# A change to a kernel

A Trainium2 kernel in raw Bass. Each change is traced through the code before it is run; then its result is given, and at the end why.

## The inputs

From the reference program:

~~~python
D_MODEL = 2048
BATCH = 1
SEQ = 256
DEPTH = 1
CHUNK = 64
MIX_WIDTH = D_MODEL
CONV_CH = MIX_WIDTH // 2
SSM_CH = MIX_WIDTH - CONV_CH
CONV_WIDTH = 31
SSM_GROUP_WIDTH = 16
SSM_GROUPS = SSM_CH // SSM_GROUP_WIDTH
SSM_STATE = 64
IN_COLS = 2 * CONV_CH + 2 * SSM_CH
N_GROUPS = 4
EXPERTS_PER_GROUP = 8
TOP_K = 2
D_EXPERT = 512
EPS = 1e-6
kernel_name = 'hymba_conformer_s5_hmoe_trunk'
~~~

The reference program's inputs, by name, type and shape:

~~~text
x: float32 [1, 256, 2048]
c: float32 [1, 2048]
w_ada: float32 [1, 2048, 12288]
b_ada: float32 [1, 12288]
norm1_g: float32 [1, 2048]
w_in: float32 [1, 2048, 4096]
conv_w: float32 [1, 31, 1024]
conv_b: float32 [1, 1024]
conv_ln_g: float32 [1, 1024]
conv_ln_b: float32 [1, 1024]
ssm_a_re: float32 [1, 64, 64]
ssm_a_im: float32 [1, 64, 64]
ssm_b_re: float32 [1, 64, 64, 16]
ssm_b_im: float32 [1, 64, 64, 16]
ssm_c_re: float32 [1, 64, 16, 64]
ssm_c_im: float32 [1, 64, 16, 64]
ssm_d: float32 [1, 1024]
ssm_log_dt: float32 [1, 64]
out_norm_conv_g: float32 [1, 1024]
out_norm_ssm_g: float32 [1, 1024]
w_out: float32 [1, 2048, 2048]
norm2_g: float32 [1, 2048]
router_group_w: float32 [1, 2048, 4]
router_group_b: float32 [1, 4]
router_expert_w: float32 [1, 4, 2048, 8]
router_expert_b: float32 [1, 4, 8]
exp_w_gate: float32 [1, 4, 8, 2048, 512]
exp_w_up: float32 [1, 4, 8, 2048, 512]
exp_w_down: float32 [1, 4, 8, 512, 2048]
final_norm_g: float32 [2048]
~~~

## The kernel

This version passes the check below. Parts that the changes do not touch are left out, as marked.

~~~python
import math
from contextlib import ExitStack
import concourse.bass as bass
from concourse import mybir
ALU = mybir.AluOpType
ACT = mybir.ActivationFunctionType
AX = mybir.AxisListType
F32 = mybir.dt.float32
I32 = mybir.dt.int32
U32 = mybir.dt.uint32
P = 128
D = 2048
T = 256
TT = T // P
KD = D // P
CH = 1024
CT_ = CH // P
TAPS = 31
PAD = TAPS - 1
G, HG, S = 64, 16, 64
PAIRS = G // 2
QUADS = PAIRS // 4
HALF = T // 2
NG, NE, F = 4, 8, 512
EXP = NG * NE
SLOTS = 64
HALF_SLOTS = SLOTS // TT
BE = 4
NB = EXP // BE
JOBS = (T // SLOTS) * NB
N = 512
EPS = 1e-6
MAGIC = 1.5 * 2.0 ** 23
TWO_PI_DOWN = 6.283185
PI_DOWN = 3.1415925
C1 = 6.28125
C2 = 0.0019350051879882812
C3 = 2 * math.pi - C1 - C2
RING = 12
UNIT = 2048
A_UNITS, B_UNITS, C_UNITS, D_UNITS = 36, 76, 32, 48
D_BASE = A_UNITS + B_UNITS + C_UNITS
assert D_BASE % RING == 0 and D_UNITS % RING == 0
A_LIST = [("scale", 0, i) for i in range(4)] + [("shift", 0, i) for i in range(4)]
for _b in range(3):
    A_LIST += [("scale", _b + 1, 0), ("scale", _b + 1, 1), ("u", _b, 0), ("scale", _b + 1, 2), ("scale", _b + 1, 3)]
    A_LIST += [("shift", _b + 1, i) for i in range(4)]
A_LIST += [("u", 3, 0)]
assert len(A_LIST) == A_UNITS
U_BANKS = [2, 3]
CHUNKS = [(1536, "gate", 4), (512, "value", 0), (1024, "gate", 0), (0, "value", 0), (2560, "u", 4),
          (3072, "out_gate", 0), (3584, "out_gate", 4)]
VALUE_1, VALUE_0, U_1 = 1, 3, 4
ADA_PARTS = [2, 3, 4, 5]
STEPS_B = 28
def ada_in_step(g):
    if g < 12:
        return 0
    return 1 if g < 16 else 3 if g < 20 else 4
ADA_FIRST = [sum(ada_in_step(x) for x in range(g)) for g in range(STEPS_B + 1)]
PART_END = [next(g for g in range(STEPS_B) if ADA_FIRST[g + 1] >= KD * (n + 1)) for n in range(3)]
DRIVE_AT = [1, 4, 11, 19, 60, 65, 70, 78]
READ_AT = [10, 17, 23, 29, 68, 73, 81, 86]
SUM_AT = [63, 74, 82]
def side_jobs(slot):
    return [("read", q) for q in range(QUADS) if READ_AT[q] == slot] + \
        [("drive", q) for q in range(QUADS) if DRIVE_AT[q] == slot] + \
        [("sum", n) for n in range(3) if SUM_AT[n] == slot]
def reads_before(slot):
    return sum(x < slot for x in READ_AT)
def sums_before(slot):
    return sum(x < slot for x in SUM_AT)
def stored_before(chunk, b):
    return 2 + 2 * (chunk - 1) + b + 1 if chunk else 0
JOB_LOADS = [(stage, pr, u2, x) for pr in range(2) for stage in range(2) for u2 in range(2) for x in range(2)] + \
    [(2, pr, u2, x) for pr in range(2) for u2 in range(2) for x in range(2)]
RING_PAIRS = RING // 2
assert len(JOB_LOADS) == D_UNITS // 2 and len(JOB_LOADS) % RING_PAIRS == 0
STEPS = [(pr, stage, u) for pr in range(2) for stage in range(2) for u in range(4)]
def trunk(nc, a, out):
    ctx = ExitStack()
    with ctx:
        def sb(name, shape, dt=F32):
            return ctx.enter_context(nc.sbuf_tensor(name, shape, dt))
        def sem(name):
            return ctx.enter_context(nc.semaphore(name))
        ring = sb("ring", [P, RING, UNIT])
        KB = 256
        arena = sb("arena", [P, 122 * KB])
        def at(kb, words, parts=P):
            o = int(kb * KB)
            return arena[0:parts, o:o + words]
        hT = at(0, 16 * KB).rearrange("p (k t) -> p k t", k=KD)
        cosT = at(16, 16 * KB).rearrange("p (q t) -> p q t", q=PAIRS)
        sinT = at(32, 16 * KB).rearrange("p (q t) -> p q t", q=PAIRS)
        uT = at(48, 8 * KB).rearrange("p (c t) -> p c t", c=CT_)
        zT = at(56, CT_ * (PAD + T)).rearrange("p (c t) -> p c t", c=CT_)
        rot = at(66, 32 * KB).rearrange("p (b w r t) -> p b w r t", b=2, w=2, r=4)
        driveT = at(98, 8 * KB).rearrange("p (c q s) -> p c q s", c=2, q=QUADS)
        readT = at(106, 8 * KB).rearrange("p (c q s) -> p c q s", c=2, q=QUADS)
        vals = at(114, 4 * KB).rearrange("p (c t) -> p c t", c=4)
        sgT = at(32, 8 * KB).rearrange("p (c t) -> p c t", c=CT_)
        xr = at(66, 16 * KB).rearrange("p (t d) -> p t d", t=TT)
        bst = at(82, 16 * KB, 32).rearrange("p (c s) -> p c s", c=2)
        cst = at(48, 4 * KB).rearrange("p (n s) -> p n s", n=16)
        cexp = at(70, 8 * KB).rearrange("p (n g s) -> p n g s", n=16, g=2)
        cwst = at(98, 4 * KB, TAPS + 1)
        vst = at(63, P, 88)
        prm = at(52, 18 * P, 32).rearrange("p (n s) -> p n s", n=18)
        btmp = at(102, 4 * KB).rearrange("p (n f) -> p n f", n=2)
        bdiag = at(114, 8 * KB).rearrange("p (c r g h) -> p c r g h", c=2, r=PAIRS, g=2)
        conv = at(16, 8 * KB).rearrange("p (c t) -> p c t", c=CT_)
        sq = at(56, 8 * KB).rearrange("p (c t) -> p c t", c=CT_)
        stat = at(114, 2 * T).rearrange("p (n t) -> p n t", n=2)
        mean_w = at(116, P)
        csum = at(117, T)
        x1sq = at(24, N)
        x1T = at(0, 16 * KB).rearrange("p (k t) -> p k t", k=KD)
        x1 = at(66, 16 * KB).rearrange("p (t d) -> p t d", t=TT)
        gate1 = at(82, 8 * KB)
        gtmp = at(90, 4 * KB).rearrange("p (b n) -> p b n", b=2)
        xT = at(16, 16 * KB).rearrange("p (k t) -> p k t", k=KD)
        x1p = at(32, 16 * KB).rearrange("p (t k q) -> p t k q", t=TT, k=KD)
        acc = x1
        yexp = [at(kb, 8 * KB).rearrange("p (n c) -> p n c", n=4) for kb in (48, 4)]
        silu = at(56, 2 * KB)
        hid = at(58, 2 * KB)
        hidT = [at(kb, 2 * KB).rearrange("p (j s) -> p j s", j=4) for kb in (60, 12)]
        onehot = at(63, KB)
        pick = at(62, KB)
        wpick = at(64, KB)
        junk = at(2, 2 * KB)
        wpickT = at(90, KB).rearrange("p (r q) -> p r q", r=2)
        EXTRA = [at(kb, 2 * UNIT) for kb in (98, 0)]
        gate2 = at(98, 8 * KB)
        fgain = at(106, 8 * KB)
        ident = sb("ident", [P, P])
        iota = sb("iota", [P, SLOTS])
        ccol = sb("ccol", [P, KD])
        modc = at(64.5, 3 * KD)
        g1, shift_bias, scale_bias = (modc[:, i * KD:(i + 1) * KD] for i in range(3))
        g2 = sb("g2", [P, KD])
        mod = sb("mod", [P, 6, KD])
        bada = sb("bada", [P, 4, KD])
# ... lines 145 to 162 left out
        def small(shape, dt_=F32, parts=P):
            words = math.prod(shape)
            v = arena[0:parts, place[0]:place[0] + words]
            place[0] += words
            if dt_ != F32:
                v = v.bitcast(dt_)
            if len(shape) == 2:
                v = v.rearrange("p (a b) -> p a b", a=shape[0])
            if len(shape) == 3:
                v = v.rearrange("p (a b c) -> p a b c", a=shape[0], b=shape[1])
            return v
        before = small([P])
# ... lines 175 to 206 left out
        ps = ctx.enter_context(nc.psum_tensor("ps", [P, 8, N], F32))
        ab_dram = nc.dram_tensor("scale_shift_scratch", [2, D], F32, kind="Internal").ap()
        gate_dram = nc.dram_tensor("gate_scratch", [2, D], F32, kind="Internal").ap()
# ... lines 210 to 266 left out
        side_done = sem("side_bank_done")
        side_stored = sem("side_bank_stored")
        pads_ready = sem("conv_pads_ready")
        drive_done = sem("drive_done")
# ... lines 271 to 277 left out
        sums = sem("sums_done")
        sum_kept = sem("sums_kept")
# ... lines 280 to 349 left out
        def col(v):
            return v.rearrange("(p k) -> p k", k=KD)
        B_LIST = []
# ... lines 353 to 357 left out
        C_ORDER = [(n, q) for n in range(3) for q in (0, 1)] + [(n, q) for n in range(3) for q in (2, 3)] \
            + [(3, q) for q in range(4)]
        C_LIST = []
# ... lines 361 to 365 left out
        C_BASE = A_UNITS + B_UNITS
        OUT_AT = [C_BASE + C_LIST.index(("out", m)) for m in range(16)]
        GATE2_AT = [C_BASE + C_LIST.index(("gate2", i)) for i in range(KD)]
        CONSUMED = C_BASE + 16
        def consumed_by(n):
            return n + 1 - sum(x < n for x in GATE2_AT)
        OUT_BANKS = [(0, 1), (4, 5), (2, 3), (0, 1)]
        LAST_LOADS = (22, 23)
        SUM_BANKS, LAST_SUM_BANKS = (6, 4), (6, 0)
        HELD = len(EXTRA)
        def load_pair(load, first):
            return load if first and load < RING_PAIRS else (load - HELD) % RING_PAIRS
        def load_place(load, first):
            if first and RING_PAIRS <= load < RING_PAIRS + HELD:
                return EXTRA[load - RING_PAIRS]
            p2 = load_pair(load, first)
            return ring[:, 2 * p2:2 * p2 + 2, :].rearrange("p a n -> p (a n)")
        def job_unit(m, x, first):
            q, half = divmod(m, 2)
            return load_place(2 * q + x, first)[:, half * UNIT:(half + 1) * UNIT]
        def load_count(load, first):
            before_job = D_BASE // RING
            return 16 * (before_job + 1 + (load if first and load < RING_PAIRS else load - HELD) // RING_PAIRS)
        def units_gone(load):
            return CONSUMED + 4 * (load // 2) + 3 + load % 2
        block = ctx.enter_context(nc.Block())
        @block.sync
        def _(sp):
# ... lines 394 to 396 left out
            def slot_free(n):
                last = n - RING
                if last in GATE2_AT:
                    i = GATE2_AT.index(last)
                    if i < KD - 1:
                        sp.wait_ge(rolled, i + 2)
                    else:
                        sp.wait_ge(gate2_summed, 1)
                elif last >= 0:
                    sp.wait_ge(consumed, consumed_by(last))
            def start(n, dst, src):
                slot_free(n)
                sp.dma_start(dst, src).then_inc(landed[n % RING], 16)
# ... lines 410 to 468 left out
            def last_units(j, e0):
                sp.wait_ge(consumed, j * D_UNITS + units_gone(LAST_LOADS[-1] - RING_PAIRS))
                for half in range(2):
                    for load in LAST_LOADS:
                        stage, pr, u2, x = JOB_LOADS[load]
                        e = e0 + (2 * pr + x)
                        src = w_down[bass.ds(e, 1), u2 * 2 * P:(u2 + 1) * 2 * P, :].rearrange("e (p i) n -> i (e p) n", i=2)
                        slot = 2 * load_pair(load, False) + half
                        sp.dma_start(ring[:, slot, :], src[half]).then_inc(landed[slot], 16)
            HIDDEN, DOWN = range(0, 16), range(16, 24)
            job_loads(0, 0, HIDDEN, True)
            with sp.Fori(0, NB - 1) as j:
                job_loads(j, j * BE, DOWN)
                job_loads(j + 1, j * BE + BE, HIDDEN)
            sp.wait_ge(jobs_ready, 1)
            j_last = sp.value_load(job_last[0:1, 0:1], min_val=NB - 1, max_val=JOBS - 1)
            with sp.If(j_last > NB - 1):
                with sp.Fori(NB - 1, j_last) as j:
                    e0 = sp.value_load(jobi[0:1, bass.ds(j, 1)], min_val=0, max_val=EXP - BE)
                    job_loads(j, e0, DOWN)
                    e1 = sp.value_load(jobi[0:1, bass.ds(j + 1, 1)], min_val=0, max_val=EXP - BE)
                    job_loads(j + 1, e1, HIDDEN)
            e_last = sp.value_load(jobi[0:1, bass.ds(j_last, 1)], min_val=0, max_val=EXP - BE)
            job_loads(j_last, e_last, DOWN[:-2])
            last_units(j_last, e_last)
            for n in range(2 * TT):
                t, h = divmod(n, 2)
# ... lines 496 to 500 left out
        def _(pe):
            mm = nc.tensor.matmul
            def tr(dst, src, k):
                return nc.tensor.transpose(dst, src, ident[0:k, 0:k])
            def arrived(n):
                pe.wait_ge(landed[n % RING], 16 * (n // RING + 1))
                return n % RING
            def column_unit(n, kind, b, i):
                bank = 6 if kind == "scale" else 7
                if b and i == 0:
                    pe.wait_ge(col_kept, 2 * b - (kind == "scale"))
                s = arrived(n)
                for j in range(4):
                    k = 4 * i + j
                    last = mm(ps[32 * j:32 * j + 32, bank, :], ccol[:, k:k + 1].to_broadcast([P, 32]),
                              ring[:, s, j * N:(j + 1) * N], start=(i == 0), stop=(i == 3), skip_group_check=True)
                last.then_inc(consumed, 1)
                if i == 3:
                    pe.drain().then_inc(ada_done, 1)
            def columns(x):
                pe.wait_ge(ada_copied, x + 1)
                for j in range(4):
                    last = mm(ps[:, 6 + x % 2, j:j + 1], modrow[:, j * P:(j + 1) * P], thirty_second, start=True, stop=True)
                last.then_inc(col_done, 1)
            def turn_x(g):
                if g >= 4:
                    pe.wait_ge((x_even, x_odd)[g % 2], g // 2 - 1)
                for i in range(2):
                    k = 2 * g + i
                    for t in range(TT):
                        pe.wait_ge(x_normed, t + 1)
                        last = tr(ps[:, g % 4, i * T + t * P:i * T + (t + 1) * P], xr[:, t, k * P:(k + 1) * P], P)
                last.then_inc(x_turned, 1)
# ... lines 534 to 538 left out
                def tiles(pair, kk):
                    k = 4 * b + kk
                    pe.wait_ge(h_ready, k + 1)
                    for j in range(2):
                        o = kk * N + (2 * pair + j) * P
                        last = mm(ps[:, U_BANKS[pair], j * T:(j + 1) * T], ring[:, s, o:o + P], hT[:, k, :],
                                  start=(k == 0 and j == 0), stop=(k == KD - 1), skip_group_check=True)
                    return last
# ... lines 547 to 559 left out
            def turn_small():
                pe.wait_ge(setup_landed, 16 * 10)
                for c in range(CT_):
                    tr(ps[:, 5, c * 32:(c + 1) * 32], cwst[:, c * P:(c + 1) * P], 32)
                tr(ps[:, 5, 256:344], vst, 88)
                pe.wait_ge(params_ready, 1)
                for i, slot in enumerate((6, 10, 15, 16)):
                    last = tr(ps[:, 5, 344 + i * 32:344 + (i + 1) * 32], prm[:, slot, :], 32)
                last.then_inc(cw_turned, 1)
            def turn_router(part):
                if part == 0:
                    pe.wait_ge(wr_landed, 16 * 5)
                    for e in range(EXP):
                        o = P * (NG + e // NE * NE) + e % NE
                        last = tr(ps[:, 4, e * KD:(e + 1) * KD], wst[:, o:o + (P - 1) * NE + 1:NE], KD)
                else:
                    pe.wait_ge(cw_stored, 1)
                    for e in range(NG):
                        last = tr(ps[:, 5, e * KD:(e + 1) * KD], wst[:, e:e + (P - 1) * NG + 1:NG], KD)
                last.then_inc(wr_turned, 1)
            def turn_b():
                pe.wait_ge(b_landed, 16 * 2)
                pe.wait_ge(wr_staged, 2)
                for c in range(2):
                    for h in range(HG):
                        last = tr(ps[:, 4 + c, h * 32:(h + 1) * 32],
                                  bst[:, c, :].rearrange("p (s h) -> p h s", h=HG)[:, h, :], 32)
                last.then_inc(b_turned, 1)
# ... lines 588 to 603 left out
            def a_unit(n):
                kind, b, i = A_LIST[n]
                if kind == "u":
                    u_unit(n, b)
                else:
                    column_unit(n, kind, b, i)
# ... lines 610 to 612 left out
            a_unit(2)
            pe.wait_ge(consts_ready, 1)
            for g in range(4):
                turn_x(g)
            a_unit(3)
            for g in range(4, 8):
                turn_x(g)
            a_unit(4)
            turn_small()
            a_unit(5)
            columns(0)
            turn_router(0)
            a_unit(6)
            turn_router(1)
            a_unit(7)
            turn_b()
            columns(1)
            for n in range(8, 13):
                a_unit(n)
            turn_blocks(0)
            turn_blocks(1)
            columns(2)
            a_unit(13)
            a_unit(14)
            turn_blocks(2)
            turn_blocks(3)
            a_unit(15)
            a_unit(16)
            turn_blocks(4)
            columns(3)
            turn_blocks(5)
            for n in range(17, 20):
                a_unit(n)
            turn_blocks(6)
            for n in range(20, 22):
                a_unit(n)
            turn_blocks(7)
            columns(4)
            for n in range(22, 26):
                a_unit(n)
            columns(5)
            for n in range(26, 31):
                a_unit(n)
            columns(6)
            for n in range(31, 35):
                a_unit(n)
            columns(7)
            a_unit(35)
            def ada_unit(n, i, k):
                if k == 0:
                    if i:
                        pe.wait_ge(ada_copied, 8 + i)
                    else:
                        pe.wait_ge(chunk_stored, 1)
                s = arrived(n)
                for j in range(4):
                    last = mm(ps[32 * j:32 * j + 32, 2, :], ccol[:, k:k + 1].to_broadcast([P, 32]), ring[:, s, j * N:(j + 1) * N],
                              start=(k == 0), stop=(k == KD - 1), skip_group_check=True)
                last.then_inc(consumed, 1)
                if k == KD - 1:
                    pe.drain().then_inc(ada_done, 1)
            def chunk_unit(n, it, u, middle):
                s = arrived(n)
                for kk in range(4):
                    if kk == 2:
                        middle()
                    k = 4 * u + kk
                    for j in range(4):
                        if it and k == 0 and j % 2 == 0:
                            pe.wait_ge(chunk_stored, stored_before(it, j // 2))
                        last = mm(ps[:, j // 2, (j % 2) * T:(j % 2 + 1) * T],
                                  ring[:, s, kk * N + j * P:kk * N + (j + 1) * P], hT[:, k, :],
                                  start=(k == 0 and j % 2 == 0), stop=(k == KD - 1), skip_group_check=True)
                last.then_inc(consumed, 1)
                if u == 3:
                    pe.drain().then_inc(chunk_done, 1)
            def channel_sum(n):
                pe.wait_ge(sum_consts, 1)
                pe.wait_ge(reduced, n + 1)
                if n < 3:
                    pe.wait_ge(side_stored, reads_before(SUM_AT[n]))
                    if n:
                        pe.wait_ge(sum_kept, n)
                else:
                    pe.wait_ge(drive_read, QUADS)
                mm(ps[:, 3 if n < 3 else 7, 0:T], mean_w, csum, start=True, stop=True).then_inc(sums, 1)
            def side(slot):
                for job, q in side_jobs(slot):
                    if job == "drive":
                        pe.wait_ge(chunk_stored, q // 2 + 1 if q < 4 else 2 + 2 * U_1 + q // 2 - 1)
                        if q:
                            pe.wait_ge(drive_read, q)
                        else:
                            pe.wait_ge(bc_stored, 12)
                            pe.wait_ge(col_kept, 8)
                        for c in range(2):
                            for r in range(4):
                                rr = slice(32 * r, 32 * r + 32)
                                last = mm(ps[:, 4 + r, c * T:(c + 1) * T], driveT[rr, c, q, :], uT[rr, q, :],
                                          start=True, stop=True)
                        last.then_inc(drive_done, 1)
                    elif job == "read":
                        if q:
                            pe.wait_ge(side_stored, q)
                        else:
                            pe.wait_ge(chunk_stored, 2)
                        if sums_before(slot):
                            pe.wait_ge(sum_kept, sums_before(slot))
                        pe.wait_ge(states_ready, q + 1)
                        pe.wait_ge(skip_ready, q + 1)
                        b = q % 2
                        mm(ps[:, 3, 0:T], skip[:, :], uT[:, q, :], start=True, stop=False, skip_group_check=True)
                        for c, w, x in ((0, 0, 0), (0, 1, 1), (1, 0, 1), (1, 1, 0)):
                            for r in range(4):
                                last = mm(ps[32 * r:32 * r + 32, 3, 0:T], readT[:, c, q, 32 * r:32 * r + 32],
                                          rot[:, b, w, r, x * T:(x + 1) * T], start=False,
                                          stop=(c == 1 and w == 1), skip_group_check=True)
                        last.then_inc(side_done, 1)
                    else:
                        channel_sum(q)
            for m, (g, kind, i, k) in enumerate(B_LIST):
                n = A_UNITS + m
                if kind == "in":
                    side(3 * g)
                    chunk_unit(n, i, k, lambda: side(3 * g + 1))
                    side(3 * g + 2)
                else:
                    ada_unit(n, i, k)
            def out_units(ms):
                for m in ms:
                    c, q = C_ORDER[m]
                    s = arrived(OUT_AT[m])
                    src, k0 = (uT, 4 * q - 8) if q >= 2 else (conv, 4 * q)
                    if m == 0:
                        pe.wait_ge(chunk_stored, 16)
                        pe.wait_ge(ada_copied, 11)
                        pe.wait_ge(yc_ready, CT_)
                    if m == 2:
                        pe.wait_ge(drive_read, QUADS)
                    if m == 4:
                        pe.wait_ge(side_stored, QUADS)
                        pe.wait_ge(sum_kept, 3)
                    if m == 6:
                        pe.wait_ge(ys_ready, CT_)
                    for kk in range(4):
                        for t in range(TT):
                            if m == 12 and kk == 0:
                                pe.wait_ge(x1_ready, t + 1)
                            first = q == 0 and kk == 0
                            end = q == 3 and kk == 3
                            last = mm(ps[:, OUT_BANKS[c][t], :], src[:, k0 + kk, t * P:(t + 1) * P],
                                      ring[:, s, kk * N:(kk + 1) * N], start=first, stop=end, skip_group_check=True)
                    last.then_inc(consumed, 1)
                    if q == 3:
                        pe.drain().then_inc(out_done, 1)
            def turn_x1(n):
                for t in range(TT):
                    pe.wait_ge(x1_ready, 2 * n + t + 1)
                    for h in range(2):
                        if n:
                            pe.wait_ge(x1_kept, 2 * n + h - 1)
# ... lines 774 to 780 left out
            def logits(n):
                for k in range(4 * n, 4 * n + 4):
                    if k < 14:
                        pe.wait_ge(x1_kept, k // 2 + 1)
                    else:
                        pe.wait_ge(x1_last_kept, 1)
                    last = mm(ps[0:NG + EXP, 4, 0:T], wr[:, k, :], x1T[:, k, :], start=(k == 0), stop=(k == KD - 1),
                              skip_group_check=True)
                return last
# ... lines 790 to 842 left out
            def weights(j, m, first=False):
                if m % 2 == 0:
                    for load in (m, m + 1):
                        if first and RING_PAIRS <= load < RING_PAIRS + HELD:
                            pe.wait_ge(extra_landed[load - RING_PAIRS], 16)
                        elif first and load < RING_PAIRS:
                            pe.wait_ge(landed[2 * load_pair(load, first)], load_count(load, first))
                        else:
                            pe.wait_ge(landed[2 * load_pair(load, first)], j * 64 + load_count(load, first))
            def last_halves():
                for load in LAST_LOADS:
                    pe.wait_ge(landed[2 * load_pair(load, False) + 1], 16 * (D_BASE // RING + 1))
# ... lines 855 to 872 left out
                                  stop=(k == KD - 1), skip_group_check=True)
                        if kk == 3:
                            last.then_inc(consumed, 1)
                if u == 3:
                    pe.drain().then_inc((gate_done, up_done)[stage], 1)
            def turn_hidden(j, pr):
                pe.wait_ge(hidden_ready, j * 2 + pr + 1)
                for i in range(4):
                    o = i // 2 * 2 * P + i % 2
                    last = tr(ps[:, 2 - 2 * pr, i * P:(i + 1) * P], hid[:, o:o + 2 * P - 1:2], P)
                last.then_inc(hidden_turned, 1)
            def turn_picks(j):
                pe.wait_ge(wpicks_ready, j + 1)
                for pr in range(2):
                    last = tr(ps[:, 6, pr * P:(pr + 1) * P], wpick[:, pr * P:(pr + 1) * P], P)
                last.then_inc(picks_turned, 1)
            def down(j, pr, u, last_job=False):
                if u == 0:
                    pe.wait_ge(hidden_stored, j * 2 + pr + 1)
                m = 16 + 4 * pr + u
                weights(j, m)
                if last_job and pr == 1 and u == 3:
                    last_halves()
                for n in range(4):
                    if u == 0 and pr == 1:
                        pe.wait_ge(down_stored, j * 8 + n + 1)
                    for t in range(TT):
                        for x in range(2):
                            src, dst = 64 * x + 32 * t, 64 * t + 32 * x
                            last = mm(ps[dst:dst + 32, 2 + n, :], hidT[pr][:, u, src:src + 32],
                                      job_unit(m, x, False)[:, n * N:(n + 1) * N], start=(u == 0), stop=(u == 3),
                                      skip_group_check=True)
                            if n == 3 and t == 1:
                                last.then_inc(consumed, 1)
                    if u == 3:
                        pe.drain().then_inc(down_done, 1)
            def combine(j, n, banks):
                if n == 0:
                    pe.wait_ge(scatter_ready, j + 1)
                if n >= 2:
                    pe.wait_ge(added, j * 8 + 2 * n - 2)
                for pr in range(2):
                    for t in range(TT):
                        rows = slice(64 * t, 64 * t + 64)
                        last = mm(ps[:, banks[n % 2] + t, :], wpickT[rows, pr, :], yexp[pr][rows, n, :], start=(pr == 0),
                                  stop=(pr == 1), skip_group_check=True)
                        if pr == 1:
                            last.then_inc(combined, 1)
            def job(j):
                for i in range(8):
                    down(j, i // 4, i % 4)
                    if i == 0:
                        turn_hidden(j, 1)
                        pe.wait_ge(scatter_ready, j + 1)
                    gather(j + 1, i)
                for i in range(16):
                    gate_up(j + 1, i)
                    if i == 0:
                        pe.wait_ge(down_stored, j * 8 + 8)
                        pe.wait_ge(tok_even, j * 8 + 16)
                        pe.wait_ge(tok_odd, j * 8 + 16)
                    if i < 8 and i % 2 == 0:
                        combine(j, i // 2, SUM_BANKS)
                    if i == 8:
                        turn_hidden(j + 1, 0)
                    if i == 9:
                        pe.wait_ge(added, j * 8 + 8)
                        turn_picks(j + 1)
            pe.wait_ge(x1_permuted, 8)
            gather(0, 0)
            gather(0, 1)
            for i in range(16):
                if i < 3:
                    gather(0, 2 * i + 2)
                    gather(0, 2 * i + 3)
                gate_up(0, i, True)
                if i == 8:
                    turn_hidden(0, 0)
                if i == 9:
                    turn_picks(0)
            with pe.Fori(0, NB - 1) as j:
                job(j)
            pe.wait_ge(jobs_ready, 1)
            j_last = pe.value_load(job_last[0:1, 0:1], min_val=NB - 1, max_val=JOBS - 1)
            with pe.If(j_last > NB - 1):
                with pe.Fori(NB - 1, j_last) as j:
                    job(j)
            for i in range(8):
                down(j_last, i // 4, i % 4, True)
                if i == 0:
                    turn_hidden(j_last, 1)
            for n in range(4):
                pe.wait_ge(down_stored, j_last * 8 + 4 + n + 1)
                combine(j_last, n, LAST_SUM_BANKS)
        @block.scalar
        def _(act):
            A = nc.scalar.activation
            for dst, src in (
                (ldt[:, :], a["ssm_log_dt"][0].rearrange("(r g) -> r g", g=2)),
                (prm[:, 0, :], a["ssm_a_re"][0].rearrange("(r g) s -> r (g s)", g=2)),
                (prm[:, 1, :], a["ssm_a_im"][0].rearrange("(r g) s -> r (g s)", g=2)),
            ):
                act.dma_start(dst, src).then_inc(ssm_landed, 16)
            act.wait_ge(c_landed, 16)
            A(ccol[:, :], ccol[:, :], ACT.Silu).then_inc(c_silu, 1)
            for dst, src in (
                (cwst[0:16, :], a["conv_w"][0, 0:16, :]),
                (cwst[16:TAPS, :], a["conv_w"][0, 16:TAPS, :]),
                (cwst[TAPS:TAPS + 1, :], a["conv_b"]),
            ):
                act.dma_start(dst, src).then_inc(setup_landed, 16)
            act.wait_ge(ssm_landed, 16 * 3)
            A(dt[:, :], ldt[:, :], ACT.Exp).then_inc(dt_ready, 1)
            for dst, src in (
                (vst[0:8, :], a["conv_ln_g"][0].rearrange("(c p) -> c p", p=P)),
                (vst[8:16, :], a["conv_ln_b"][0].rearrange("(c p) -> c p", p=P)),
                (vst[16:24, :], a["out_norm_conv_g"][0].rearrange("(c p) -> c p", p=P)),
                (vst[24:32, :], a["out_norm_ssm_g"][0].rearrange("(c p) -> c p", p=P)),
                (vst[32:40, :], a["ssm_d"][0].rearrange("(c p) -> c p", p=P)),
                (vst[40:56, :], a["norm1_g"][0].rearrange("(k p) -> k p", p=P)),
                (vst[56:88, :], a["b_ada"][0, 0:2 * D].rearrange("(k p) -> k p", p=P)),
            ):
                act.dma_start(dst, src).then_inc(setup_landed, 16)
            act.wait_ge(decay_in, 1)
            A(prm[:, 6, :], prm[:, 2, :], ACT.Exp).then_inc(decay_ready, 1)
            act.wait_ge(angle_in, 1)
            A(prm[:, 7, :], prm[:, 5, :], ACT.Sin).then_inc(angle_ready, 1)
            A(prm[:, 9, :], prm[:, 5, :], ACT.Abs).then_inc(angle_ready, 1)
            act.wait_ge(angle_ready, 2)
            A(prm[:, 8, :], prm[:, 9, :], ACT.Sin, scale=-1.0, bias=halfpi[0:32, :]).then_inc(angle_ready, 1)
            for dst, src in (
                (wst[:, 0:P * NG], a["router_group_w"][0].rearrange("(k p) g -> k (p g)", k=KD)),
                (wst[:, P * NG:P * (NG + NE)], a["router_expert_w"][0, 0].rearrange("(k p) e -> k (p e)", k=KD)),
                (wst[:, P * (NG + NE):P * (NG + 2 * NE)], a["router_expert_w"][0, 1].rearrange("(k p) e -> k (p e)", k=KD)),
                (wst[:, P * (NG + 2 * NE):P * (NG + 3 * NE)], a["router_expert_w"][0, 2].rearrange("(k p) e -> k (p e)", k=KD)),
                (wst[:, P * (NG + 3 * NE):P * (NG + 4 * NE)], a["router_expert_w"][0, 3].rearrange("(k p) e -> k (p e)", k=KD)),
            ):
                act.dma_start(dst, src).then_inc(wr_landed, 16)
            for t in range(TT):
                act.wait_ge(x_landed[t], 16)
                A(at(8 * t, UNIT), xr[:, t, :], ACT.Square, accum_out=ss[:, t:t + 1]).then_inc(x_squares, 1)
            act.wait_ge(x_var, 1)
            A(rstd[:, 2:4], rstd[:, 0:2], ACT.Sqrt).then_inc(x_root, 1)
            for dst, src in (
                (bst[:, 0, :], a["ssm_b_re"][0].rearrange("(r g) s h -> r (g s h)", g=2)),
                (bst[:, 1, :], a["ssm_b_im"][0].rearrange("(r g) s h -> r (g s h)", g=2)),
            ):
                act.dma_start(dst, src).then_inc(b_landed, 16)
            for dst, src in (
                (cst[:, 0:8, :], a["ssm_c_re"][0].rearrange("g (hh h) s -> (g hh) h s", hh=2)),
                (cst[:, 8:16, :], a["ssm_c_im"][0].rearrange("g (hh h) s -> (g hh) h s", hh=2)),
            ):
                act.dma_start(dst, src).then_inc(cm_landed, 16)
            def keep_x(g):
                act.wait_ge(x_turned, g + 1)
                nc.scalar.copy(hT[:, 2 * g:2 * g + 2, :].rearrange("p k t -> p (k t)"), ps[:, g % 4, :]).then_inc(x_even, 1)
            def column_copy(x):
                act.wait_ge(ada_done, x + 1)
                if x:
                    act.wait_ge(col_done, x)
                nc.scalar.copy(modrow[:, :], ps[:, 6 + x % 2, :]).then_inc(ada_copied, 1)
            def keep_drive(r):
                act.wait_ge(bc_turned, r + 1)
                c, q = r // 2, (r % 2) * 4
                nc.scalar.copy(driveT[:, c, q:q + 4, :].rearrange("p q s -> p (q s)"), ps[:, 4 + r % 2, :]).then_inc(bc_stored, 1)
            def keep_read(r):
                act.wait_ge(bc_turned, r + 1)
                act.wait_ge(blocks_zero, 2)
                c, o = (r - 4) // 2, (r % 2) * 4
                for g in range(2):
                    rows = slice(64 * g, 64 * g + 64)
                    dst = readT[rows, c, :, :].rearrange("p q s -> p (q s)").rearrange("p (n g a h) -> p g n a h", g=2, a=2, h=8)
                    src = ps[rows, 4 + r % 2, :].rearrange("p (h n g a) -> p g n a h", h=4, g=2, a=2)
                    nc.scalar.copy(dst[:, g, :, :, o:o + 4], src[:, g, :, :, :]).then_inc(bc_stored, 1)
# ... lines 1047 to 1089 left out
            def ada_copy(n):
                act.wait_ge(ada_done, 8 + n + 1)
                if n:
                    act.wait_ge(columns_ready, n)
                else:
                    act.wait_ge(col_done, 8)
                nc.scalar.copy(modrow[:, :], ps[:, 2 if n < 3 else 3, :]).then_inc(ada_copied, 1)
            def keep_chunk(it):
                act.wait_ge(chunk_done, 2 + it + 1)
                _c0, kind, tile = CHUNKS[it]
                func, dst = {"u": (ACT.Copy, uT), "gate": (ACT.Sigmoid, zT[:, :, PAD:]), "value": (ACT.Copy, vals), "out_gate": (ACT.Sigmoid, sgT)}[kind]
                if it == VALUE_0:
                    act.wait_ge(z_ready, 1)
                if kind == "out_gate":
                    act.wait_ge(states_ready, 4)
                for b in range(2):
                    c = tile + 2 * b
                    A(dst[:, c:c + 2, :], ps[:, b, :].rearrange("p (c t) -> p c t", c=2), func).then_inc(chunk_stored, 1)
            def side(slot):
                for job, q in side_jobs(slot):
                    if job == "read":
                        act.wait_ge(side_done, q + 1)
                        A(uT[:, q, :], ps[:, 3, 0:T], ACT.Gelu_apprx_tanh).then_inc(side_stored, 1)
                    if job == "sum":
                        act.wait_ge(sums, q + 1)
                        if q == 0:
# ... lines 1116 to 1148 left out
            def turned(n, h):
                act.wait_ge(x1_turned, 2 * n + h + 1)
                nc.scalar.copy(x1T[:, 4 * n + 2 * h:4 * n + 2 * h + 2, :].rearrange("p k t -> p (k t)"),
                               ps[:, 6 + h, :]).then_inc(x1_kept, 1)
            def square_x1(c):
                for t in range(TT):
                    n = 2 * c + t
                    act.wait_ge(x1_ready, n + 1)
                    if n:
                        act.wait_ge(x1_squares, n)
                    A(x1sq, x1[:, t, c * N:(c + 1) * N], ACT.Square,
                      accum_out=ss[:, t * 4 + c:t * 4 + c + 1]).then_inc(x1_squares, 1)
            def permute_x1(c):
                if c == 0:
                    act.wait_ge(sums, 4)
                for t in range(TT):
                    nc.scalar.copy(x1p[:, t, :, 32 * c:32 * c + 32],
                                   x1[:, t, c * N:(c + 1) * N].rearrange("p (q k) -> p k q", k=KD)).then_inc(x1_permuted, 1)
# ... lines 1167 to 1190 left out
            def odd_tokens(j, k):
                act.wait_ge(gathered, j * 2 * KD + 2 * k + 2)
                A(xT[:, k, :], ps[:, 7, 0:T], ACT.Identity, scale=mod[:, 4, k:k + 1],
                  bias=mod[:, 3, k:k + 1]).then_inc(tok_odd, 1)
            def gate_silus(j, pr):
                act.wait_ge(gate_done, j * 2 + pr + 1)
                A(silu, ps[:, 0, :], ACT.Silu).then_inc(gate_silu, 1)
            def store_hidden(j, pr):
                act.wait_ge(hidden_turned, j * 2 + pr + 1)
                nc.scalar.copy(hidT[pr].rearrange("p j s -> p (j s)"), ps[:, 2 - 2 * pr, :]).then_inc(hidden_stored, 1)
            def job(j):
                store_hidden(j, 1)
                for k in range(1, KD, 2):
                    odd_tokens(j + 1, k)
                gate_silus(j + 1, 0)
                store_hidden(j + 1, 0)
                gate_silus(j + 1, 1)
# ... lines 1208 to 1216 left out
            act.dma_start(fgain, a["final_norm_g"].rearrange("(o d) -> o d", o=1).to_broadcast([P, D])).then_inc(gain_landed, 16)
            with act.Fori(0, NB - 1) as j:
                job(j)
            act.wait_ge(jobs_ready, 1)
            j_last = act.value_load(job_last[0:1, 0:1], min_val=NB - 1, max_val=JOBS - 1)
            with act.If(j_last > NB - 1):
                with act.Fori(NB - 1, j_last) as j:
                    job(j)
            store_hidden(j_last, 1)
            def final_root(t):
                act.wait_ge(fin_var, t + 1)
                A(rstd[:, 2 + t:3 + t], rstd[:, t:t + 1], ACT.Sqrt).then_inc(fin_root, 1)
            A(junk[:, 0:1], ones[:, 0:1], ACT.Sqrt).then_inc(root_table, 1)
            act.wait_ge(root_table, 1)
            for i in range(8):
                n, t = divmod(i, TT)
                act.wait_ge(added, j_last * 8 + i + 1)
                if i:
                    act.wait_ge(fin_sq, i)
# ... lines 1236 to 1239 left out
        def _(pool):
            gp_ = nc.gpsimd
            n = [0]
            def link(ins):
                n[0] += 1
                ins.then_inc(pool_order, 1)
                pool.wait_ge(pool_order, n[0])
# ... lines 1247 to 1258 left out
            def diagonal(q):
                if q:
                    pool.wait_ge(side_done, q)
                gp_.tensor_scalar(skip[:, :], ident[:, :], vT[:, 4, q:q + 1], None, ALU.mult).then_inc(skip_ready, 1)
# ... lines 1263 to 1297 left out
            pool.wait_ge(counts_ready, 1)
            rounds = JOBS // NB
            most, flag, pos, e0, r0 = (jb[:, i, :] for i in range(5))
            over = jm[:, 0, 0:EXP]
            link(gp_.memset(flag[:, 0:NB], 1.0))
            link(gp_.memset(jobtab[:, :, JOBS:], 0.0))
            for r in range(rounds):
                rb = slice(r * NB, (r + 1) * NB)
                if r:
                    link(gp_.tensor_scalar(over, counts, float(r * HALF_SLOTS), None, ALU.is_gt))
                    link(gp_.tensor_tensor(jm[:, 1, 0:16], over[:, 0:EXP:2], over[:, 1:EXP:2], ALU.add))
                    link(gp_.tensor_tensor(flag[:, rb], jm[:, 1, 0:16:2], jm[:, 1, 1:16:2], ALU.add))
                    link(gp_.tensor_scalar(flag[:, rb], flag[:, rb], 1.0, None, ALU.min))
                link(gp_.tensor_scalar(e0[:, rb], iota[:, 0:NB], float(BE), None, ALU.mult))
                link(gp_.memset(r0[:, rb], float(r * HALF_SLOTS)))
            link(gp_.memset(jm, 1.0))
# ... lines 1314 to 1316 left out
            def row_sums(dst):
                w = JOBS // 2
                while w:
                    link(gp_.tensor_tensor(jm[:, :, 0:w], jm[:, :, 0:w], jm[:, :, w:2 * w], ALU.add))
                    w //= 2
                link(gp_.tensor_copy(dst, jm[:, :, 0]))
# ... lines 1323 to 1337 left out
        def _(dve):
            V = nc.vector
            n = [0]
            def link(ins):
                n[0] += 1
                ins.then_inc(vec_order, 1)
                dve.wait_ge(vec_order, n[0])
# ... lines 1345 to 1353 left out
            def by_group(v):
                return v.rearrange("p (g s) -> p g s", g=2)
# ... lines 1356 to 1489 left out
            def z_tiles(h, turn):
                dve.wait_ge(chunk_stored, 2 + 2 * (VALUE_0, VALUE_1)[h] + 2)
                dve.wait_ge(pads_ready, 1)
                z = zT[:, 4 * h:4 * h + 4, PAD:]
                V.tensor_tensor(z, z, vals, ALU.mult).then_inc(z_ready, 1)
                dve.wait_ge(z_ready, turn + 1)
# ... lines 1496 to 1510 left out
            def over_tiles(v):
                return v.unsqueeze(1).to_broadcast([P, CT_, T])
            def add_tiles(v):
                V.tensor_reduce(csum, v.rearrange("p c t -> p t c"), AX.X, ALU.add).then_inc(reduced, 1)
            def centre():
                dve.wait_ge(sum_kept, 1)
                V.tensor_tensor(conv, conv, over_tiles(stat[:, 0, :]), ALU.subtract).then_inc(centred, 1)
            def add_squares(n):
                dve.wait_ge(squares, n)
                dve.wait_ge(sums, n)
                add_tiles(sq)
            def scale_conv():
                dve.wait_ge(sum_kept, 2)
                dve.wait_ge(centred, 1)
                link(V.reciprocal(stat[:, 1, :], stat[:, 1, :]))
                V.tensor_tensor(conv, conv, over_tiles(stat[:, 1, :]), ALU.mult).then_inc(scaled, 1)
            def norm_conv():
                dve.wait_ge(sum_kept, 3)
                link(V.reciprocal(stat[:, 0, :], stat[:, 0, :]))
                for c in range(CT_):
                    V.scalar_tensor_tensor(conv[:, c, :], conv[:, c, :], vT[:, 2, c:c + 1], stat[:, 0, :], ALU.mult,
                                           ALU.mult).then_inc(yc_ready, 1)
# ... lines 1533 to 1548 left out
            dve.wait_ge(chunk_stored, 16)
            dve.wait_ge(side_stored, QUADS)
            V.tensor_tensor(uT, uT, sgT, ALU.mult).then_inc(gated, 1)
            dve.wait_ge(squares, 3)
# ... lines 1553 to 1559 left out
            def roll(first, last):
                for i in range(first, last):
                    n, unit = GATE2_AT[i], ring[:, GATE2_AT[i] % RING, :]
                    dve.wait_ge(landed[n % RING], 16 * (n // RING + 1))
                    if i == 0:
                        V.tensor_scalar(unit, unit, ccol[:, 0:1], None, ALU.mult).then_inc(rolled, 1)
                    else:
                        dve.wait_ge(rolled, i)
                        V.scalar_tensor_tensor(unit, unit, ccol[:, i:i + 1], ring[:, GATE2_AT[i - 1] % RING, :], ALU.mult,
                                               ALU.add).then_inc(rolled, 1)
            def residual(c):
                for t in range(TT):
                    dve.wait_ge(out_done, c + 1)
                    link(V.tensor_tensor(gtmp[:, t, :], ps[:, OUT_BANKS[c][t], :], gate1[:, c * N:(c + 1) * N], ALU.mult))
                    cc = slice(c * N, (c + 1) * N)
                    V.tensor_tensor(x1[:, t, cc], x1[:, t, cc], gtmp[:, t, :], ALU.add).then_inc(x1_ready, 1)
                    dve.wait_ge(x1_ready, 2 * c + t + 1)
# ... lines 1577 to 1656 left out
            PICK_STEPS = 3
# ... lines 1658 to 1660 left out
            def slots(v):
                return v.rearrange("p (n s) -> p n s", s=HALF_SLOTS)
# ... lines 1663 to 1681 left out
            def even_tokens(j, i):
                k = 2 * i
                dve.wait_ge(gathered, j * 2 * KD + 2 * k + 2)
                V.tensor_scalar(xT[:, k, :], ps[:, 6, 0:T], mod[:, 4, k:k + 1],
                                mod[:, 3, k:k + 1], ALU.mult, ALU.add).then_inc(tok_even, 1)
            def store_down(j, pr):
                for n in range(4):
                    dve.wait_ge(down_done, j * 8 + 4 * pr + n + 1)
                    V.tensor_tensor(yexp[pr][:, n, :], ps[:, 2 + n, :], gate2[:, n * N:(n + 1) * N],
                                    ALU.mult).then_inc(down_stored, 1)
            def hidden(j, pr):
                dve.wait_ge(up_done, j * 2 + pr + 1)
                dve.wait_ge(gate_silu, j * 2 + pr + 1)
                V.tensor_tensor(hid, silu, ps[:, 1, :], ALU.mult).then_inc(hidden_ready, 1)
            def store_picks(j):
                dve.wait_ge(picks_turned, j + 1)
                V.tensor_copy(wpickT.rearrange("p r q -> p (r q)"), ps[:, 6, 0:T]).then_inc(scatter_ready, 1)
            def add(j, n, t, bank):
                cc = slice(n * N, (n + 1) * N)
                dve.wait_ge(combined, j * 8 + 2 * n + 2)
                V.tensor_tensor(acc[:, t, cc], acc[:, t, cc], ps[:, bank + t, :], ALU.add).then_inc(added, 1)
            def job(j, next_picks):
                for i in range(8):
                    if i % 4 == 3:
                        store_down(j, i // 4)
                    even_tokens(j + 1, i)
                for m in range(8):
                    add(j, m // 2, m % 2, SUM_BANKS[m // 2 % 2])
                dve.wait_ge(added, j * 8 + 8)
                hidden(j + 1, 0)
                store_picks(j + 1)
                next_picks()
                hidden(j + 1, 1)
            def listed_picks(j):
                e0 = dve.value_load(jobi[0:1, bass.ds(j, 1)], min_val=0, max_val=EXP - BE)
                dve.wait_ge(tok_odd, j * 8)
                picks(j, e0, jobtab[:, 1, bass.ds(j, 1)])
            def counted_picks(j):
                dve.wait_ge(tok_odd, j * 8)
                picks(j, j * BE, None)
# ... lines 1722 to 1728 left out
            dve.wait_ge(gate2_landed, 16)
            with dve.Fori(0, NB - 2) as j:
                job(j, lambda: counted_picks(j + 2))
            def first_listed():
                dve.wait_ge(jobs_ready, 1)
                e0 = dve.value_load(jobi[0:1, NB:NB + 1], min_val=0, max_val=EXP - BE)
                dve.wait_ge(tok_odd, NB * 8)
                picks(NB, e0, jobtab[:, 1, NB:NB + 1])
            job(NB - 2, first_listed)
            j_last = dve.value_load(job_last[0:1, 0:1], min_val=NB - 1, max_val=JOBS - 1)
            with dve.If(j_last > NB - 1):
                with dve.Fori(NB - 1, j_last) as j:
                    job(j, lambda: listed_picks(j + 2))
            def final_var(t):
                dve.wait_ge(fin_sq, 2 * 3 + t + 1)
                link(V.tensor_reduce(rstd[:, t:t + 1], ss[:, 4 * t:4 * t + 4], AX.X, ALU.add))
                V.tensor_scalar(rstd[:, t:t + 1], rstd[:, t:t + 1], 1.0 / D, EPS, ALU.mult, ALU.add).then_inc(fin_var, 1)
            def final_rows(t):
                dve.wait_ge(fin_root, t + 1)
                link(V.reciprocal(rstd[:, t:t + 1], rstd[:, 2 + t:3 + t]))
                for h in range(2):
                    cc = slice(h * D // 2, (h + 1) * D // 2)
                    V.scalar_tensor_tensor(acc[:, t, cc], acc[:, t, cc], rstd[:, t:t + 1], fgain[:, cc], ALU.mult,
                                           ALU.mult).then_inc(fin_out, 1)
            store_down(j_last, 0)
            store_down(j_last, 1)
            for m in range(8):
                add(j_last, m // 2, m % 2, LAST_SUM_BANKS[m // 2 % 2])
            dve.wait_ge(gain_landed, 16)
            dve.wait_ge(added, j_last * 8 + 8)
            for t in range(TT):
                final_var(t)
            for t in range(TT):
                final_rows(t)
NAMES = ["x", "c", "w_ada", "b_ada", "norm1_g", "w_in", "conv_w", "conv_b", "conv_ln_g", "conv_ln_b", "ssm_a_re",
# ... lines 1764 to 1766 left out
def kernel(**inputs):
    import numpy as np
    import concourse.bacc as bacc
    from concourse.bass_utils import run_bass_kernel_spmd
    nc = bacc.Bacc("TRN2", target_bir_lowering=False, num_devices=1, dynamic_dma_scratch_size=1024)
    arrays, aps = {}, {}
    for name in NAMES:
        arr = np.ascontiguousarray(inputs[name])
        arrays[f"in_{name}"] = arr
        aps[name] = nc.dram_tensor(f"in_{name}", arr.shape, mybir.dt.from_np(arr.dtype), kind="ExternalInput").ap()
    out = nc.dram_tensor("out_x", [1, T, D], F32, kind="ExternalOutput").ap()
# ... lines 1778 to 1781 left out
~~~

## The check

Each version is built for the chip and then run in the instruction-level simulator with its race detector on. The run must end, and the outputs must be finite and agree with the reference within bounds. A version can fail by a data race, a semaphore race, a deadlock, NaN or inf, wrong values, a read of memory that it has not written, or a refusal by the build. The simulator fills memory that was never written with NaN and refuses most reads of bytes that still belong to an earlier tile. The race detector takes semaphore waits and drains, with what follows from them, as order. Queue order serves between TensorE's matmuls and transposes, except in the row-tile case below; on another engine it does not order a compute instruction's write after an earlier compute instruction's read, whatever the distance. It also counts as data races, when nothing orders them, two engines on one PSUM bank and 32-partition quadrant, reads included; two matmuls from different row tiles of one tiling mode into one bank and quadrant; and two Pool instructions in which different Q7 cores both read or both write the same 16 partitions, the cores being counted from each operand's start partition. A wait on an engine's compute instruction covers its earlier compute instructions. Most reads of SBUF or PSUM bytes last written under another tensor's name are refused, padding included.

## Change 1, to the kernel above

~~~diff
--- before.py
+++ after.py
@@ -61,7 +61,7 @@
 PART_END = [next(g for g in range(STEPS_B) if ADA_FIRST[g + 1] >= KD * (n + 1)) for n in range(3)]
 DRIVE_AT = [1, 4, 11, 19, 60, 65, 70, 78]
 READ_AT = [10, 17, 23, 29, 68, 73, 81, 86]
-SUM_AT = [63, 74, 82]
+SUM_AT = [63, 74, 81]
 def side_jobs(slot):
     return [("read", q) for q in range(QUADS) if READ_AT[q] == slot] + \
         [("drive", q) for q in range(QUADS) if DRIVE_AT[q] == slot] + \
@@ -950,13 +950,10 @@
                     turn_hidden(0, 0)
                 if i == 9:
                     turn_picks(0)
-            with pe.Fori(0, NB - 1) as j:
-                job(j)
             pe.wait_ge(jobs_ready, 1)
             j_last = pe.value_load(job_last[0:1, 0:1], min_val=NB - 1, max_val=JOBS - 1)
-            with pe.If(j_last > NB - 1):
-                with pe.Fori(NB - 1, j_last) as j:
-                    job(j)
+            with pe.Fori(0, j_last) as j:
+                job(j)
             for i in range(8):
                 down(j_last, i // 4, i % 4, True)
                 if i == 0:
~~~

### Trace

1. The hunks:
- Hunk 1: `SUM_AT[2]` goes from 82 to 81. It feeds `side_jobs`, `sums_before` and `reads_before(SUM_AT[n])`. It touches PSUM bank 3 columns 0:256 and the semaphores `side_done`, `side_stored`, `sums` and `sum_kept`, on both PE and ACT, and `reduced` on PE.
- Hunk 2: the PE job loops `Fori(0, NB - 1)` and `If(j_last > NB - 1)` with `Fori(NB - 1, j_last)` become one `Fori(0, j_last)`. The wait `jobs_ready >= 1` and the `value_load` of `job_last` now precede every trip.

2. Slot tables after hunk 1. `READ_AT = [10, 17, 23, 29, 68, 73, 81, 86]`, so slot 81 now holds two jobs. `side_jobs(81)` lists reads first, giving `[("read", 6), ("sum", 2)]`. `side_jobs(82)` is empty. Slot 81 = 3*27, so PE meets it in `side(3 * g)` at g = 27, before that chunk unit.

3. Counts. `reads_before(81)` counts x < 81: 10, 17, 23, 29, 68, 73, which is 6. With the old value 82 it was 7, since 81 < 82. `sums_before(81)` counts 63 and 74, which is 2 as before. `sums_before(86)` is 3 as before. So the wait inside the third sum, `pe.wait_ge(side_stored, reads_before(SUM_AT[n]))`, falls from 7 to 6.

4. PE at slot 81, read 6: it waits `side_stored >= 6`, `sum_kept >= 2`, `states_ready >= 7` and `skip_ready >= 7`. It then writes `ps[:, 3, 0:T]` with the skip matmul and sixteen quadrant matmuls, the last one incrementing `side_done` to 7. ACT takes it with `act.wait_ge(side_done, q + 1)`, i.e. 7, then `A(uT[:, q, :], ps[:, 3, 0:T], ACT.Gelu_apprx_tanh).then_inc(side_stored, 1)`, which raises `side_stored` to 7.

5. PE at slot 81, sum 2, directly behind: `sum_consts >= 1`, `reduced >= 3`, `side_stored >= 6`, `sum_kept >= 2`, then `mm(ps[:, 3 if n < 3 else 7, 0:T], mean_w, csum, start=True, stop=True)`. The bank is 3, the same columns and all four quadrants. Does any wait put this write after the Gelu of read 6? `side_stored >= 6` was already met before read 6 began. `sum_kept >= 2` was met too. Neither covers the seventh Gelu.

6. Could `reduced >= 3` cover it? That increment comes from DVE, through `add_tiles(sq)` in `add_squares`, whose printed waits are `squares` and `sums`. For the third reduction, `sums` is 2, met by slot 74. The producer of the second `squares` lies in omitted lines. If it ran on ACT behind the slot 81 jobs, ACT would instead stand at `act.wait_ge(sums, q + 1)` for a sum that waits on it, which would be a hang. No printed line shows that placement, and nothing printed chains `squares` to the read 6 Gelu. The suspicion of step 5 stands.

7. Effect: after read 6's last matmul, PE may go straight to the sum matmul with `start=True` into bank 3 while ACT reads that bank. The Trainium skill's PSUM page says a TensorE write and a ScalarE read on one bank and quadrant must be guarded by semaphore; otherwise they collide and the reader gets wrong data. If the sum finishes first, the Gelu reads channel sums in place of read 6. TensorE queue order orders only the two PE writes.

8. The other direction: ACT handles read 6 then sum 2 in its own slot 81, in the order PE issues them, so `side_done` 7 and `sums` 3 arrive as expected. Read 7 waits `side_stored >= 7` and `sum_kept >= 3`, both reachable. Sums 0 and 1 keep `reads_before(63)` = 4 and `reads_before(74)` = 6, with no read in their slots, so their guards hold.

9. Hunk 2, trips: `j_last` has min_val 7 = NB - 1. The old loops ran j = 0..6 and then 7..j_last-1; the new one runs 0..j_last-1, the same sequence. With `j_last` = 7 it is 0..6, and the tail takes 7. All counts in `job(j)` are linear in j, so their values stay.

10. Does the early `jobs_ready` wait close a cycle? The printed Pool work on the job list starts from `counts_ready` and is linked only to itself through `pool_order`; its end is omitted. Nothing printed there waits for a PE trip such as `combined` or `down_done`. PE's earlier `gather(0, …)`, `gate_up(0, …)` and `turn_picks(0)` are already issued. DVE's `counted_picks` need not precede `jobs_ready` by any printed line. The cost is delay only, as far as the lines show.

11. Weighing: hunk 2 closes on the printed lines. Hunk 1 leaves PE's third channel-sum write and ACT's seventh side-bank read unordered on bank 3, on every schedule. Wrong values could follow, but the detector should report the unordered pair first. A hang through the omitted `squares` placement is a lesser possibility. The forecast is a data race.

Verdict before the run: it fails with a data race (chance of passing: 3 in 100).

### Result

The version failed with a data race.

~~~text
PsumBankConflict: PSUM bank conflict (core 0): Activation READ(ps) and the earlier PE WRITE(ps) both use PSUM bank 3, partitions 0-31, and nothing orders them: the earlier instruction is PE instruction #1179 and engine Activation is only synchronized with PE instructions through #1178.
Prior Instruction I-2375 :  PE Matmult wait:S[sums_kept]>=2 out=[dt.float32@ps_set+1536:[[4096, 128], [1, 256]]] in=[dt.float32@arena_set+29952:[[31232, 128], [1, 256]], dt.float32@arena_set+29696:[[31232, 128], [1, 128]]] start_tensor_calc=True stop_tensor_calc=True tile_size=(128, 128) tile_position=(0, 0)  update:S[sums_done]++1
Current Instruction I-3823 : ACT Activation wait:S[side_bank_done]>=7 out=[dt.float32@arena_set+13824:[[31232, 128], [1, 256]]] in=[dt.float32@ps_set+1536:[[4096, 128], [1, 256]], 0, 1, 0] func=ActivationFunctionType.Gelu_apprx_tanh  update:S[side_bank_stored]++1
~~~

## Trying a fix

Steps 5 and 7 found this fault: the PE matmul I-2375 (`sums_kept` >= 2) is the third sum, and I-3823 (`side_bank_done` >= 7) is read 6's Gelu on bank 3. The wait must count same-slot reads, giving `side_stored` >= 7 while slot 81 stays.

~~~diff
--- before.py
+++ after.py
@@ -691,5 +691,5 @@
                 pe.wait_ge(reduced, n + 1)
                 if n < 3:
-                    pe.wait_ge(side_stored, reads_before(SUM_AT[n]))
+                    pe.wait_ge(side_stored, reads_before(SUM_AT[n] + 1))
                     if n:
                         pe.wait_ge(sum_kept, n)
~~~

The three sum waits become 4, 6 and 7, so only the third changes. Both engines take read 6 before sum 2, so the seventh Gelu can finish without that sum and no cycle appears there. The failed run issued the sum before that Gelu, so `reduced` >= 3 does not need it either. The remaining risk is the merged loop: the producer of `jobs_ready` is partly left out, and a dependence on a PE trip would deadlock. That seems unlikely. Chance of passing: 90 in 100.

The patched version passed the check.

The run confirms that slot 81 can hold read 6 and sum 2 with the wait raised to 7; the patched version was not run on a chip. The patch cures the fault and adds no further order: the waits of sums 0 and 1 stay at 4 and 6. It gives up the overlap of the third sum, and of PE's work behind it, with read 6's Gelu. The single `Fori(0, j_last)` was tested only together with hunk 1. The forecast's view of what `jobs_ready` needs is a guess at left-out lines.

## Why change 1 failed

The deciding rule is in the Trainium skill's PSUM page: a TensorE write and a ScalarE read of one bank and quadrant need a semaphore between them. Before the change slot 82 protected these lines, since `reads_before(82)` counts the read at 81. On a chip (not run), that page gives a hardware error and wrong data for a collision, and a sum landing first would feed the Gelu wrong values.

The trace in hindsight. The forecast was right. Step 5 decided it, on the counts of step 3, and both hold: the wait for 6 was already met before read 6, and no printed wait stood between the Gelu and the sum.

Step 6 rested on the left-out producer of `squares`. The failing run settles that nothing hidden there orders the pair, and the patched version shows in the simulator that the feared hang is absent when slot 81 holds both jobs. Step 10 rested on left-out Pool lines. The patched version keeps the single `Fori(0, j_last)` and the early `jobs_ready` wait, so no cycle arises in the simulator.

To carry over. When a job is moved in a slot table onto a slot that already holds another user of the same PSUM bank, recompute each wait derived from a strict `x < slot` count and check that it includes the job issued just before in that slot.
